# A change to a kernel

A Trainium2 kernel in Tile. Each change is traced through the code before it is run; then its result is given, and at the end why.

## The inputs

From the reference program:

~~~python
D_MODEL = 1024
BATCH = 1
SEQ = 512
DEPTH = 2
A_HEADS = 4
A_HEAD_DIM = 128
D_A = A_HEADS * A_HEAD_DIM
CHUNK = 128
B_GROUPS = 4
D_B = D_MODEL - D_A
B_CONV = 3
D_IN_AB = 2 * D_A + 3 * D_B
D_RNN = D_MODEL
LRU_HEADS = 8
LRU_HEAD_DIM = D_RNN // LRU_HEADS
C_CONV = 4
LRU_C = 8.0
N_GROUPS = 4
EXPERTS_PER_GROUP = 8
N_EXPERTS = N_GROUPS * EXPERTS_PER_GROUP
TOP_K = 2
D_EXPERT = 512
MOE_BLOCK = 128
N_EVEN = (DEPTH + 1) // 2
N_ODD = DEPTH // 2
EPS = 1e-6
CHUNK_2 = 64
Q_BLOCK = 128
NEG = -1e30
FOX_HEADS = 4
FOX_DIM = 64
DIFF_HEADS = 4
DIFF_QK = 64
DIFF_V = 2 * DIFF_QK
MLA_HEADS = 4
MLA_NOPE = 64
MLA_ROPE = 32
MLA_V = 64
MLA_Q_RANK = 256
MLA_KV_RANK = 128
ROPE_THETA = 10000.0
D_FF = 2816
CONV_W = 3
MIX_WIDTH = FOX_HEADS * FOX_DIM + DIFF_HEADS * DIFF_V + MLA_HEADS * MLA_V
IN_COLS = sum(IN_SIZES)
_drawn_inputs = setup_inputs
def setup_inputs(seed=0):
    out = dict(first_inputs(seed))
    for name, value in second_inputs(seed + 1).items():
        if name != "x":
            out[name + "_2"] = value
    return out
def setup_inputs(seed=0):
    import zlib
    import numpy as np
    out = dict(_drawn_inputs(seed))
    spreads = {}
    factors = {'c_b_a': 8.0,
     'c_b_x': 7.112,
     'moe_b_rg': 4.892,
     'diff_norm_g_2': 4.125,
     'q_norm_g_2': 8.0,
     'kv_norm_g_2': 8.0,
     'ln2_g_2': 3.183,
     'conv_b_2': 3.207}
    for name, (base, spread) in spreads.items():
        noise = np.random.default_rng([zlib.crc32(name.encode()), seed]).standard_normal(out[name].shape)
        drawn = base * np.exp(spread * noise) if base else spread * noise
        out[name] = __import__('jax').numpy.asarray(drawn.astype(out[name].dtype))
    for name, factor in factors.items():
        out[name] = (out[name] * factor).astype(out[name].dtype)
    return out
~~~

## The kernel

This version passes the check below. Parts that the changes do not touch are left out, as marked.

~~~python
import math
from contextlib import ExitStack
import numpy as np
import concourse.bass as bass
import concourse.tile as tile
from concourse import mybir
from concourse._compat import with_exitstack
F32 = mybir.dt.float32
F32R = mybir.dt.float32r
BF = mybir.dt.bfloat16
I32 = mybir.dt.int32
AF = mybir.ActivationFunctionType
OP = mybir.AluOpType
AX = mybir.AxisListType
# ... lines 15 to 17 left out
D = 1024
# ... lines 19 to 31 left out
for _l in range(2):
    _col(("mix_g", _l), 8)
    _col(("ffn_g", _l), 8)
    _col(("ln1", _l), 8)
    _col(("ln2", _l), 8)
    _col(("cw2", _l), 132)
    _col(("cb2", _l), 44)
    _col(("qg", _l), 2)
    _col(("kvg", _l), 1)
    _col(("dg", _l), 1)
    _col(("fb", _l), 1)
# ... lines 43 to 49 left out
_col("lam", 8)
_ROWS = {}
_NROW = 0
def _row(name, n):
    global _NROW
    _ROWS[name] = (_NROW, n)
# ... lines 56 to 64 stand in the diff
    global _NCON
    _CON[name] = (_NCON, n)
    _NCON += n
_con("ident", 128)
_con("tri", 128)
# ... lines 70 to 88 left out
def _constants():
# ... lines 90 to 103 left out
    def put2(name, v, rows=slice(None)):
        o, n = _CON2[name]
        a[rows, o:o + n] = v
# ... lines 107 to 111 left out
    put2("adiag", np.concatenate(
# ... lines 113 to 116 left out
    put2("trig", np.concatenate([cos, cos, -sin, sin], 0), slice(64, 128))
    for o in (0, 64):
        for r in (0, 1, 2, 3, 32, 33, 34, 35, 8):
            put2("qbias", 1.0, slice(o + r, o + r + 1))
        put2("qbias", np.arange(T)[None, :], slice(o + 9, o + 10))
        put2("kbias", np.arange(T)[None, :], slice(o + 8, o + 9))
        put2("kbias", 1.0, slice(o + 9, o + 10))
# ... lines 124 to 128 left out
def _bcast(ap, off, n):
    return bass.AP(tensor=ap.tensor, offset=ap.offset + off, ap=[[0, 128], [1, n]])
@with_exitstack
def trunk_kernel(ctx: ExitStack, tc: tile.TileContext, a, out, stop=None):
    nc = tc.nc
    V, S, G, PE, DQ = nc.vector, nc.scalar, nc.gpsimd, nc.tensor, nc.sync
    def pool(name, bufs, es=ctx):
        return es.enter_context(tc.tile_pool(name=name, bufs=bufs, reuse_waits="tile"))
    cp = pool("const", 1)
    xp = pool("xres", 1)
    nrm = pool("nrm", 1)
    actp = pool("act", 16)
    rawp = pool("raw", 3)
    ps = ctx.enter_context(tc.tile_pool(name="ps", bufs=2, space=PSUM))
    def bank(tag, name):
        return ps.tile([128, 512], F32, name=name, tag=tag, bufs={"mm": 2, "aux": 2, "att": 4}[tag])
    x = xp.tile([128, NK, T], F32, name="x")
    cols = cp.tile([128, _NCOL], F32, name="cols")
    S.dma_start(cols, a["cols"])
    con = cp.tile([128, _NCON], F32, name="con")
# ... lines 149 to 156 stand in the diff
    def col(name, i=0):
        o = _COLS[name] + i
        return cols[:, o:o + 1]
    ident = cv("ident")
    ones = cp.tile([128, 128], F32, name="ones")
    V.memset(ones, 1.0)
    mhalf = cp.tile([128, 4], F32, name="mhalf")
    V.memset(mhalf, -0.5)
    identb = cp.tile([128, 128], BF, name="identb")
    trib = cp.tile([128, 128], BF, name="trib")
# ... lines 167 to 175 stand in the diff
        lo = p.tile([128, n], F32R, name="lo", tag=tag + "l", bufs=bufs)
        with tc.high_priority(offset=AHEAD):
            S.copy(hi, src)
            V.tensor_tensor(lo, src, hi.bitcast(F32), op=OP.subtract)
        return hi, lo
    def mm3(o, wh, wl, xh, xl, first, last):
        PE.matmul(o, wh, xh, start=first, stop=False)
        PE.matmul(o, wh, xl, start=False, stop=False)
        PE.matmul(o, wl, xh, start=False, stop=last)
    def act_tile(name):
        return actp.tile([128, 512], F32R, name=name, tag="act")
    def squares(acc, k, src, last):
        if k == 0:
            S.activation(acc, src, AF.Square)
        else:
            sq = nrm.tile([128, 512], F32, name="sq", tag="sq", bufs=2)
            S.activation(sq, src, AF.Square)
            (V if k == last else G).tensor_tensor(acc, acc, sq, op=OP.add)
# ... lines 194 to 199 left out
        return nrm.tile([128, n], F32, name=name, tag=name, bufs=bufs)
    def rsqrt_mean(src, n, scale=None):
        ms = small("ms")
        if scale is None:
            V.tensor_scalar(ms, src, 1.0 / n, EPS, op0=OP.mult, op1=OP.add)
        else:
            V.scalar_tensor_tensor(ms, src, 1.0 / n, scale, op0=OP.mult, op1=OP.mult)
            V.tensor_scalar(ms, ms, EPS, None, op0=OP.add)
# ... lines 208 to 210 left out
    def row_of(rs):
# ... lines 212 to 216 left out
        rb = nrm.tile([128, 512], F32, name="rb", tag="rb", bufs=2)
        S.copy(rb, p)
        return rb
    class Norm:
        def __init__(self, gname):
            self.gname = gname
            self.hi, self.lo = [], []
            self.acc = nrm.tile([128, 512], F32, name="acc", tag="acc", bufs=2)
        def block(self, k):
            h, l = act_tile("ah"), act_tile("al")
            S.activation(h, x[:, k, :], AF.Copy, scale=col(self.gname, k))
            V.scalar_tensor_tensor(l, x[:, k, :], col(self.gname, k), h.bitcast(F32), op0=OP.mult, op1=OP.subtract)
            self.hi.append(h)
            self.lo.append(l)
            squares(self.acc, k, x[:, k, :], NK - 1)
        def done(self):
            self.rs = rsqrt_mean(token_sums(self.acc), D)
            self.rb = row_of(self.rs)
    class NormOfNorm(Norm):
# ... lines 236 to 243 left out
        def done(self):
# ... lines 245 to 247 left out
            r1 = rsqrt_mean(token_sums(self.acc), D, scale=r2)
# ... lines 249 to 253 left out
            self.rb = row_of(self.rs)
    class Route:
        def __init__(self, l):
# ... lines 257 to 261 left out
            V.tensor_tensor(self.wg, wr[:, l, :].rearrange("p (k e) -> p k e", k=NK),
                            cols[:, go:go + NK, None].to_broadcast([128, NK, 36]), op=OP.mult)
            self.lg = None
        def block(self, k):
# ... lines 266 to 271 left out
            h, l = act_tile("hh"), act_tile("hl")
# ... lines 273 to 275 left out
            self.hh.append(h)
            self.hl.append(l)
        def done(self):
            pass
    class Nothing:
        def block(self, k):
            pass
        def done(self):
            pass
    class Final:
# ... lines 286 to 290 left out
        def done(self):
            rb = row_of(rsqrt_mean(token_sums(self.acc), D))
            for k in range(NK):
                V.scalar_tensor_tensor(x[:, k, :], x[:, k, :], col(self.gname, k), rb, op0=OP.mult, op1=OP.mult)
                (DQ if k % 2 else S).dma_start(out[k], x[:, k, :])
    class Dump(Nothing):
# ... lines 297 to 308 stand in the diff
            for k0 in range(0, nk, step):
                n = min(step, nk - k0)
                wh, wl = split(wp, raw[:, o + k0 * 128:o + (k0 + n) * 128], n * 128, "w", wb)
                for k in range(n):
                    w = slice(k * 128, k * 128 + 128)
                    mm3(p, wh[:, w], wl[:, w], hi[k0 + k], lo[k0 + k], k0 + k == 0, k0 + k == nk - 1)
            evac(b, p)
    def by_token(wp, wap, hi, lo, evac):
        pb = [bank("att", "tok") for c in range(4)]
        for k in range(NK):
            if k % 4 == 0:
                raw = load(wap[:, k * 512:k * 512 + 2048], 2048)
            if k % 2 == 0:
                wh, wl = split(wp, raw[:, k % 4 * 512:k % 4 * 512 + 1024], 1024, "w", 2)
            w = slice((k % 2) * 512, (k % 2) * 512 + 512)
            for c in range(4):
                t = slice(c * 128, c * 128 + 128)
                PE.matmul(pb[c], hi[k][:, t], wh[:, w], start=k == 0, stop=False)
                PE.matmul(pb[c], lo[k][:, t], wh[:, w], start=False, stop=False)
                PE.matmul(pb[c], hi[k][:, t], wl[:, w], start=False, stop=k == NK - 1)
        for c in range(4):
            evac(c, pb[c])
    def to_x(nxt):
        def evac(b, p):
            V.tensor_tensor(x[:, b, :], x[:, b, :], p, op=OP.add)
            nxt.block(b)
        return evac
    def mixer_ab(nm, nxt):
        with ExitStack() as es:
            tp, wp, yp = pool("abt", 2, es), pool("abw", 2, es), pool("aby", 16, es)
            rowt = tp.tile([128, 1024], F32, name="rowt", bufs=1)
            S.dma_start(rowt, _bcast(a["rows"], 0, 1024))
# ... lines 341 to 353 left out
            def v_evac(c, p):
                gv = tp.tile([128, 512], F32, name="gv", tag="gv", bufs=2)
                S.activation(gv, p, AF.Gelu_apprx_tanh, scale=nm.rs[:, c:c + 1])
# ... lines 357 to 361 left out
                V.tensor_scalar(ve, mv[:, 1:2], EPS, None, op0=OP.add)
# ... lines 363 to 365 left out
                vt = tp.tile([128, 512], F32, name="vn", tag="vn", bufs=4)
                V.tensor_tensor(vt, gv, lng, op=OP.mult)
                vn.append(vt)
            def evac(b, p):
                if b < 12:
                    j, kind = divmod(b, 3)
                    z = tp.tile([128, 514], F32, name="z", tag=f"z{kind}", bufs=2)
                    V.tensor_tensor(z[:, 2:514], p, nm.rb, op=OP.mult)
                    hold[kind] = z
                    if kind == 1:
# ... lines 376 to 379 left out
                        S.activation(cc, m[:, 2:514], AF.Copy, scale=col("bcw", 3 * j + 2))
                        V.scalar_tensor_tensor(cc, m[:, 1:513], col("bcw", 3 * j + 1), cc, op0=OP.mult, op1=OP.add)
                        V.scalar_tensor_tensor(cc, m[:, 0:512], col("bcw", 3 * j), cc, op0=OP.mult, op1=OP.add)
# ... lines 383 to 386 left out
                    if b == 11:
                        by_token(wp, a["w_v"], nm.hi, nm.lo, v_evac)
                else:
                    h = b - 12
                    u = tp.tile([128, 512], F32, name="u", tag="cc", bufs=2)
                    V.tensor_tensor(u, p, nm.rb, op=OP.mult)
                    S.activation(u, u, AF.Gelu_apprx_tanh)
                    pm = bank("att", "mix")
                    for c in range(4):
                        PE.matmul(pm[:, c * 128:(c + 1) * 128], vn[c][:, h * 128:(h + 1) * 128],
                                  wst[:, h * 128:(h + 1) * 128], start=True, stop=True)
                    mt = tp.tile([128, 4, 128], F32, name="mt", tag="gv", bufs=2)
                    V.tensor_tensor(mt, pm.rearrange("p (c t) -> p c t", c=4),
# ... lines 400 to 406 stand in the diff
    def mixer_rglru(nm, nxt):
        with ExitStack() as es:
            tp, wp, yp = pool("rgt", 2, es), pool("rgw", 2, es), pool("rgy", 16, es)
            L = tp.tile([128, 8], F32, name="lamt", bufs=1)
            ab = tp.tile([128, 8], F32, name="lamab", bufs=1)
            lc = cols[:, _COLS["lam"]:_COLS["lam"] + 8]
            V.scalar_tensor_tensor(ab, lc, -1.0, lc, op0=OP.mult, op1=OP.max)
            S.activation(ab, ab, AF.Exp, scale=-1.0)
            S.activation(ab, ab, AF.Ln, bias=one_c)
            V.scalar_tensor_tensor(L, lc, 0.0, ab, op0=OP.min, op1=OP.subtract)
            V.tensor_scalar(L, L, 8.0, None, op0=OP.mult)
            nL = tp.tile([128, 8], F32, name="nlam", bufs=1)
            V.tensor_scalar(nL, L, -1.0, None, op0=OP.mult)
# ... lines 420 to 423 left out
            def recur(j0, n):
                js = list(range(j0, j0 + n))
                rr, ii, aa = {}, {}, {}
                for j in js:
                    for nme, off, dst in (("cba", 0, rr), ("cbx", 1024, ii)):
# ... lines 429 to 431 left out
                        S.activation(t, pa, AF.Sigmoid, bias=col(nme, j))
                        dst[j] = t
                for j in js:
                    A = tp.tile([128, 512], F32, name="A", tag="A", bufs=4)
                    S.activation(A, rr[j], AF.Exp, scale=L[:, j:j + 1])
                    th = rr[j]
                    S.activation(th, th, AF.Tanh, scale=nL[:, j:j + 1])
                    a2 = tp.tile([128, 512], F32, name="a2", tag="a2", bufs=2)
                    S.activation(a2, A, AF.Square)
                    V.scalar_tensor_tensor(th, a2, 1.0, th, op0=OP.add, op1=OP.mult)
                    V.tensor_tensor(ii[j], ii[j], xrs[j], op=OP.mult)
                    aa[j] = A
                for j in js:
                    S.activation(rr[j], rr[j], AF.Sqrt)
                    V.tensor_tensor(ii[j], ii[j], rr[j], op=OP.mult)
                    hseq[j] = rr[j]
                    V.tensor_tensor_scan(rr[j], aa[j], ii[j], 0.0, op0=OP.mult, op1=OP.add)
            def evac(b, p):
                j = b % 8
                if b < 8:
                    z = tp.tile([128, 515], F32, name="zr", tag="zr", bufs=2)
                    V.memset(z[:, 0:3], 0.0)
                    V.tensor_tensor(z[:, 3:515], p, nm.rb, op=OP.mult)
                    cc = tp.tile([128, 512], F32, name="xr", tag="xr", bufs=4)
                    S.activation(cc, z[:, 3:515], AF.Identity, scale=col("ccw", 4 * j + 3), bias=col("ccb", j))
                    for t in (2, 1, 0):
                        V.scalar_tensor_tensor(cc, z[:, t:t + 512], col("ccw", 4 * j + t), cc, op0=OP.mult, op1=OP.add)
# ... lines 459 to 461 left out
                else:
                    g = tp.tile([128, 512], F32, name="gt", tag="gt", bufs=2)
                    V.tensor_tensor(g, p, nm.rb, op=OP.mult)
# ... lines 465 to 470 left out
            dense(wp, a["w_c"], 16, 2, 8, nm.hi, nm.lo, evac, early=4)
            dense(wp, a["w_co"], 8, 2, 8, yh, yl, to_x(nxt))
            nxt.done()
    def moe(l, rt, nxt):
        with ExitStack() as es:
# ... lines 476 to 478 left out
            def wload(ap, only=None):
                ts = []
                for j in range(2):
                    i = nraw[0] % 11
                    nraw[0] += 1
                    t = (only or (rawp if i % 4 == 0 else wx)).tile([128, 2048], F32, name="raw", tag="raw")
                    DQ.dma_start(t, ap[:, j * 2048:j * 2048 + 2048])
                    ts.append(t)
# ... lines 487 to 494 stand in the diff
                pt = bank("aux", "lgt")
                for c in range(4):
                    PE.transpose(pt[:, c * 36:c * 36 + 36], lgT[:, c * 128:(c + 1) * 128], ident[:36, :36])
# ... lines 498 to 504 stand in the diff
                    V.tensor_reduce(mx, vals, axis=AX.X, op=OP.max)
                    cand = tp.tile([128, 4, n], F32, name="cand", tag="cand")
                    V.tensor_tensor(cand, vals, mx[:, :, None].to_broadcast([128, 4, n]), op=OP.is_equal)
                    V.scalar_tensor_tensor(cand, cand, -16.0, io, op0=OP.mult, op1=OP.add)
                    ix = tp.tile([128, 4], F32, name="ix", tag="ix")
                    V.tensor_reduce(ix, cand, axis=AX.X, op=OP.min)
                    V.tensor_tensor(oh, io2, ix[:, :, None].to_broadcast([128, 4, n]), op=OP.is_equal)
                io4, io4b, io8, io8b = (c4(cv(n)) for n in ("iota4", "iota4b", "iota8", "iota8b"))
                gl3 = L[:, :, 0:4]
# ... lines 514 to 516 left out
                V.tensor_tensor(sel.rearrange("p (c g e) -> p c g e", c=4, g=4),
                                L[:, :, 4:36].rearrange("p c (g e) -> p c g e", g=4),
                                c4(ohg)[:, :, :, None].to_broadcast([128, 4, 4, 8]), op=OP.mult)
                V.tensor_reduce(c4(es_), sel.rearrange("p (c g e) -> p c e g", c=4, g=4), axis=AX.X, op=OP.add)
                v1, v2, oh1, oh2 = sm(4, "v1"), sm(4, "v2"), sm(32, "oh1"), sm(32, "oh2")
                top(c4(es_), 8, io8, io8b, c4(oh1), v1)
                V.scalar_tensor_tensor(es_, oh1, -3e38, es_, op0=OP.mult, op1=OP.add)
                top(c4(es_), 8, io8, io8b, c4(oh2), v2)
                OH = sm(256, "OH")
                for i, o in ((0, oh1), (1, oh2)):
                    V.tensor_tensor(OH[:, i * 128:(i + 1) * 128].rearrange("p (c g e) -> p c g e", c=4, g=4),
                                    c4(o)[:, :, None, :].to_broadcast([128, 4, 4, 8]),
                                    c4(ohg)[:, :, :, None].to_broadcast([128, 4, 4, 8]), op=OP.mult)
                Cb = sm(128, "Cb", BF)
                V.tensor_tensor(Cb, OH[:, 0:128], OH[:, 128:256], op=OP.add)
# ... lines 532 to 541 left out
                V.tensor_tensor(prod.rearrange("p (q e) -> p q e", e=32), oh8,
                                cv("iota32")[:, None, :].to_broadcast([128, 8, 32]), op=OP.mult)
                V.tensor_reduce(fsid, prod.rearrange("p (q e) -> p q e", e=32), axis=AX.X, op=OP.add)
                V.tensor_tensor(prod.rearrange("p (k q) -> p k q", k=2), OH.rearrange("p (k q) -> p k q", k=2),
                                pr[:, None, 0:128].to_broadcast([128, 2, 128]), op=OP.mult)
                V.tensor_reduce(rank, prod.rearrange("p (q e) -> p q e", e=32), axis=AX.X, op=OP.add)
                V.scalar_tensor_tensor(sid, fsid, CAP / 1024.0, rank, op0=OP.mult, op1=OP.add)
                over = sm(8, "over")
                V.tensor_scalar(over, rank, float(CAP), BIG, op0=OP.is_ge, op1=OP.mult)
                V.tensor_tensor(sid, sid, over, op=OP.add)
                def rest():
                    V.tensor_tensor(fsid, fsid, rank, op=OP.add)
                    cnt, nb, end = sm(32, "cnt"), sm(32, "nb"), sm(32, "end")
                    V.tensor_copy(cnt, pr[:, 128:160])
                    V.tensor_scalar(nb, cnt, float(CAP), None, op0=OP.is_gt)
                    V.scalar_tensor_tensor(nb, cnt, float(CAP + 256), nb, op0=OP.is_gt, op1=OP.add)
                    V.tensor_tensor_scan(end, ones[:, 0:32], nb, 0.0, op0=OP.mult, op1=OP.add)
# ... lines 559 to 561 left out
                    V.tensor_tensor(c4(gd), gl3, gm[:, :, None].to_broadcast([128, 4, 4]), op=OP.subtract)
                    S.activation(gd, gd, AF.Exp)
                    V.tensor_reduce(gs_, c4(gd), axis=AX.X, op=OP.add)
# ... lines 565 to 587 left out
            def quad(base, sids, ws, slot_gate, after):
                rel = kp.tile([128, 8], F32, name="rel", tag="rel")
                V.tensor_scalar(rel, sids, base, None, op0=OP.subtract)
                P = kp.tile([128, 4, 256], F32R, name="P", tag="P", bufs=1)
# ... lines 592 to 663 left out
            def overflow():
                nb, end, novi, ge = more
# ... lines 666 to 668 left out
                with tc.For_i(0, nov, 1):
                    eb, sb, base, sc = (mp.tile([128, 1], F32, name=nm) for nm in ("eb", "sb", "base", "sc"))
# ... lines 671 to 694 left out
            for i in range(nq):
# ... lines 696 to 703 left out
                quad(256.0 * i, sid, ws, gate_of, nxt.block if i == nq - 1 else (lambda j: None))
            nxt.done()
    def attention(l, nm, nxt):
        lam_init = 0.8 - 0.6 * math.exp(-0.3 * l)
        with ExitStack() as es:
            wp, cq = pool("atw", 2, es), pool("atc", 1, es)
            mb = cq.tile([128, 768], BF, name="mb")
            trig = cq.tile([128, 512], F32, name="trig")
            S.dma_start(trig, a["con2"][:, _CON2["trig"][0]:_CON2["trig"][0] + 512])
            cb = cq.tile([128, 512], F32, name="cb")
            S.dma_start(cb, a["con2"][:, _CON2["qbias"][0]:_CON2["qbias"][0] + 512])
            cs = cq.tile([128, 8], F32, name="cs")
            S.dma_start(cs, a["con2"][:, _CON2["qsel"][0]:_CON2["qsel"][0] + 8])
            ls = cq.tile([128, 4], F32, name="ls")
            tp, qp, op_ = pool("att", 2, es), pool("atq", 1, es), pool("ato", 16, es)
            ST = {n: qp.tile([128, 512], F32R, name=n) for n in
                  ("QA1", "QA2", "KA1", "KA2", "QB1", "QB2", "KB1", "KB2")}
            c2 = tp.tile([128, 512], F32, name="c2", tag="P", bufs=3)
            S.dma_start(c2, a["con2"][:, 0:512])
            V.tensor_copy(mb[:, 0:512], c2)
            c3 = tp.tile([128, 512], F32, name="c3", tag="P", bufs=3)
            S.dma_start(c3[:, 0:256], a["con2"][:, 512:768])
            V.tensor_copy(mb[:, 512:768], c3[:, 0:256])
            kb_ = tp.tile([128, 512], F32, name="kb", tag="P", bufs=3)
# ... lines 728 to 730 left out
            lr = tp.tile([128, 512], F32, name="lr", tag="P", bufs=3)
            S.dma_start(lr[:, 0:256], _bcast(a["rows"], _ROWS["lam", l][0], 256))
            for i in range(2):
                V.scalar_tensor_tensor(lr[:, 256:320], lr[:, i * 128:i * 128 + 64], 1.0,
                                       lr[:, i * 128 + 64:i * 128 + 128],
                                       op0=OP.mult, op1=OP.mult, accum_out=ls[:, i:i + 1])
            S.activation(ls[:, 0:2], ls[:, 0:2], AF.Exp)
            V.tensor_tensor(ls[:, 2:3], ls[:, 1:2], ls[:, 0:1], op=OP.subtract)
            V.tensor_scalar(ls[:, 3:4], ls[:, 2:3], -lam_init, None, op0=OP.add)
            nlam = ls[:, 3:4]
            oh, ol = [None] * 8, [None] * 8
            Z = {}
            def zt(tag="z"):
                return qp.tile([128, 512], F32, name=tag, tag=tag, bufs={"z": 4, "dv": 4, "ff": 1}[tag])
            def stack(q, k, hq):
                for s, n in ((0, "A"), (1, "B")):
                    u, w = (slice(0, 64), slice(64, 128)) if s == 0 else (slice(64, 128), slice(0, 64))
                    q1, q2, k1, k2 = (ST[m] for m in ("Q" + n + "1", "Q" + n + "2", "K" + n + "1", "K" + n + "2"))
                    S.copy(q1[u], q[u])
                    V.tensor_tensor(q1[w], q[u], q1[u].bitcast(F32), op=OP.subtract)
                    V.tensor_copy(q2[u], q1[u].bitcast(F32))
                    V.tensor_scalar(q2[w], cb[w], cs[w, hq[s]:hq[s] + 1], None, op0=OP.mult)
                    S.copy(k1[u], k[u])
                    V.tensor_tensor(k2[u], k[u], k1[u].bitcast(F32), op=OP.subtract)
                    S.copy(k1[w], k1[u].bitcast(F32))
            def score(s, i, p, mask):
                n = max(128 * (i + 1), 256)
                c = slice(i * 128, i * 128 + 128)
                nm_ = "AB"[s]
# ... lines 760 to 772 stand in the diff
            def transp(P, i):
                pt = bank("aux", "pt")
                for kb in range(i + 1):
                    PE.transpose(pt[:, kb * 128:kb * 128 + 128], P[:, kb * 128:kb * 128 + 128], ident)
                PT = tp.tile([128, 512], F32, name="PT", tag="PT", bufs=3)
                S.copy(PT[:, 0:128 * (i + 1)], pt[:, 0:128 * (i + 1)])
                return PT
            def put_o(b, src):
                oh[b] = op_.tile([128, 512], F32R, name="oh", tag="o")
# ... lines 782 to 788 stand in the diff
                    PTs = []
# ... lines 790 to 796 stand in the diff
                        for s in range(2):
                            PE.matmul(po[s * 64:(s + 1) * 64, i * 128:n],
                                      vt[:, kb, (vo + s) * 64:(vo + s) * 64 + 64],
                                      PTs[s][:, kb * 128:kb * 128 + 128], start=kb == 0, stop=kb == i)
                put_o(b, po)
            def fox_gates():
                z = Z["ff"]
                f, g, cum = (tp.tile([4, 512], F32, name=n, tag="P", bufs=3) for n in ("f", "g", "cum"))
                fb = cols[0:4, _COLS["fb", l]:_COLS["fb", l] + 1]
                V.tensor_scalar(f, z[0:4, :], fb, None, op0=OP.add)
                V.scalar_tensor_tensor(g, f, -1.0, f, op0=OP.mult, op1=OP.max)
                S.activation(g, g, AF.Exp, scale=-1.0)
                S.activation(g, g, AF.Ln, bias=one_c[0:4])
                V.scalar_tensor_tensor(f, f, 0.0, g, op0=OP.min, op1=OP.subtract)
                V.memset(g, 1.0)
                V.tensor_tensor_scan(cum, g, f, 0.0, op0=OP.mult, op1=OP.add)
# ... lines 813 to 819 left out
            def fox_v(b, z):
                if b == 0:
                    Z["fvt"] = qp.tile([128, 4, 256], F32, name="fvt", tag="fvt", bufs=1)
                pt = bank("aux", "fvt")
                for c in range(4):
                    PE.transpose(pt[:, c * 128:c * 128 + 128], z[:, c * 128:c * 128 + 128], ident)
# ... lines 826 to 832 stand in the diff
                for i in range(4):
                    n = 128 * (i + 1)
                    Ps = []
# ... lines 836 to 842 stand in the diff
                    V.scalar_tensor_tensor(P1[:, :n], P2[:, :n], r2, P1[:, :n], op0=OP.mult, op1=OP.add)
                    PT = transp(P1, i)
                    for kb in range(i + 1):
                        PE.matmul(po[:, i * 128:n], PT[:, kb * 128:kb * 128 + 128],
                                  Z["dv", kb][:, h * 128:h * 128 + 128], start=kb == 0, stop=kb == i)
                ss = tp.tile([128, 4], F32, name="ss", tag="ss", bufs=2)
                od = tp.tile([128, 512], F32, name="od", tag="od", bufs=1)
                for i in range(4):
                    S.activation(od[:, i * 128:i * 128 + 128], po[:, i * 128:i * 128 + 128], AF.Square,
                                 accum_out=ss[:, i:i + 1])
                V.tensor_scalar(ss, ss, 1.0 / 128, EPS, op0=OP.mult, op1=OP.add)
                G.tensor_tensor(ss, ss, mhalf, op=OP.pow)
                V.tensor_tensor(od.rearrange("p (i d) -> p i d", i=4), po.rearrange("p (i d) -> p i d", i=4),
                                ss[:, :, None].to_broadcast([128, 4, 128]), op=OP.mult)
                pt = bank("aux", "odt")
                for i in range(4):
                    PE.transpose(pt[:, i * 128:i * 128 + 128], od[:, i * 128:i * 128 + 128], ident)
                ot = tp.tile([128, 512], F32, name="ot", tag="od2", bufs=1)
                V.tensor_scalar(ot, pt, col(("dg", l)), 1.0 - lam_init, op0=OP.mult, op1=OP.mult)
                put_o(2 + h, ot)
            def rope(z):
# ... lines 864 to 866 left out
                V.tensor_tensor(z[64:96], z[64:96], t[64:96], op=OP.add)
            def normed(zs, gname, n):
                acc = nrm.tile([128, 512], F32, name="acc2", tag="acc", bufs=2)
                for b, z in enumerate(zs):
                    squares(acc, b, z, b)
# ... lines 872 to 878 stand in the diff
                return parts, rs
            def mla():
                raw = load(a["w_mla"][l], 1536)
                cqs, rq = normed([Z["c", 0], Z["c", 1]], ("qg", l), 256)
                ((ch, cl),), rkv = normed([Z["c", 2]], ("kvg", l), 128)
                rqb, rkb = row_of(rq), row_of(rkv)
                wqh, wql = split(wp, raw[:, 0:1024], 1024, "w", 2)
                wk = split(wp, raw[:, 1024:1536], 512, "w", 2)
                vm = qp.tile([128, 4, 256], F32, name="vm", tag="fvt", bufs=1)
                for c in range(4):
                    p = bank("mm", "uv")
                    t = slice(c * 128, c * 128 + 128)
                    PE.matmul(p[:, :256], ch[:, t], wk[0][:, 256:512], start=True, stop=False)
                    PE.matmul(p[:, :256], cl[:, t], wk[0][:, 256:512], start=False, stop=False)
                    PE.matmul(p[:, :256], ch[:, t], wk[1][:, 256:512], start=False, stop=True)
                    S.activation(vm[:, c, :], p[:, :256], AF.Copy, scale=rkv[:, c:c + 1])
                for b in range(2):
                    qs, ks = [], []
                    for h in (2 * b, 2 * b + 1):
                        p = bank("mm", "uq")
                        for k in range(2):
# ... lines 900 to 906 stand in the diff
                        w = slice(h * 64, h * 64 + 64)
                        mm3(p[:64], wk[0][:, w], wk[1][:, w], ch, cl, True, True)
                        kt = zt()
                        V.tensor_tensor(kt[0:64], p[0:64], rkb[0:64], op=OP.mult)
                        S.copy(kt[64:96], Z["ff"][64:96])
                        ks.append(kt)
                    def sc(s, i, p, qs=qs, ks=ks):
# ... lines 914 to 926 stand in the diff
                    V.tensor_tensor(z, p, nm.rb, op=OP.mult)
                if b == 0:
                    Z["ff"] = z
                    fox_gates()
# ... lines 931 to 949 stand in the diff
            wp, tp, yp = pool("ffw", 2, es), pool("fft", 2, es), pool("ffy", 24, es)
            cw, cb = _COLS["cw2", l], _COLS["cb2", l]
            for part, (j0, j1) in enumerate(((0, 12), (12, 22))):
                ph, plo = [], []
                hold = {}
                def evac(b, p):
# ... lines 956 to 959 left out
                    V.tensor_tensor(z[:, 2:514], p, nm.rb, op=OP.mult)
                    c = tp.tile([128, 512], F32, name="c", tag="c", bufs=4)
                    S.activation(c, z[:, 2:514], AF.Identity, scale=cols[:, cw + 3 * blk + 2:cw + 3 * blk + 3],
                                 bias=cols[:, cb + blk:cb + blk + 1])
                    for t in (1, 0):
                        V.scalar_tensor_tensor(c, z[:, t:t + 512], cols[:, cw + 3 * blk + t:cw + 3 * blk + t + 1],
                                               c, op0=OP.mult, op1=OP.add)
# ... lines 967 to 969 left out
                    else:
# ... lines 971 to 975 left out
                        ph.append(h)
                        plo.append(lt)
                nj = j1 - j0
                dense(wp, a[f"w_up{part}"][l], 2 * nj, 2, 8, nm.hi, nm.lo, evac, early=0 if part else 4)
                dense(wp, a[f"w_dn{part}"][l], 8, 1, nj, ph, plo, to_x(nxt if part else Nothing()))
            nxt.done()
    makers = [lambda: Norm(("mix_g", 0)), lambda: Route(0), lambda: Norm(("mix_g", 1)), lambda: Route(1),
              lambda: NormOfNorm("final", ("ln1", 0)), lambda: Norm(("ln2", 0)), lambda: Norm(("ln1", 1)),
              lambda: Norm(("ln2", 1)), lambda: Final("final2")]
    phases = [mixer_ab, lambda r, n: moe(0, r, n), mixer_rglru, lambda r, n: moe(1, r, n),
# ... lines 986 to 994 stand in the diff
    cur.done()
    for i, f in enumerate(phases):
        nxt = makers[i + 1]() if stop is None or i < stop else Dump()
        f(cur, nxt)
        cur = nxt
        if stop == i:
            return
def pack(inp):
    f = {k: np.asarray(v) for k, v in inp.items()}
    def tform(w, order, per):
        K = w.shape[0]
        nb = len(order)
        o = np.zeros((-(-nb // per), 128, per, K // 128, 128), np.float32)
        for i, c in enumerate(order):
            blk = w[:, c] if not isinstance(c, int) else w[:, c * 128:(c + 1) * 128]
            o[i // per, :, i % per] = blk.reshape(K // 128, 128, 128).transpose(1, 0, 2)
        return o.reshape(o.shape[0], 128, per * K)
    def mform(w):
        K, N = w.shape
        return np.ascontiguousarray(w.reshape(K // 128, 128, N).transpose(1, 0, 2)).reshape(128, -1)
    A = {}
    A["xT"] = np.ascontiguousarray(f["x"][0].T).reshape(8, 128, T)
# ... lines 1017 to 1043 left out
    putc("lam", cb(f["c_lambda"][0]))
    A["cols"] = cols
    rows = np.zeros((1, _NROW), np.float32)
    def putr(name, v):
        o, n = _ROWS[name]
        rows[0, o:o + n] = v
    putr("a_ln_g", f["a_ln_g"][0])
    putr("a_ws_b", f["a_ws_b"][0].reshape(-1))
    for l in range(2):
        putr(("rb", l), np.concatenate([f["moe_b_rg"][l], f["moe_b_re"][l]]))
        putr(("lam", l), np.concatenate([f["lam_q1_2"][l], f["lam_k1_2"][l], f["lam_q2_2"][l], f["lam_k2_2"][l]]))
    A["rows"] = rows
    A["con"], A["con2"] = _constants()
    w = f["ab_w_in"][0]
    A["w_v"] = mform(w[:, 512:1024])
# ... lines 1059 to 1061 left out
    A["w_ab"] = tform(w, order + [0, 1, 2, 3], 2)
    A["wsT"] = np.ascontiguousarray(f["a_ws"][0].transpose(2, 0, 1)).reshape(128, 512)
    w = f["ab_w_out"][0]
    A["w_abo"] = tform(np.concatenate([w[512:], w[:512]], 0), list(range(8)), 2)
    A["w_c"] = tform(f["c_w_in"][0], list(range(8, 16)) + list(range(8)), 2)
    A["w_co"] = tform(f["c_w_out"][0], list(range(8)), 2)
    A["w_ax"] = np.concatenate([f[n][0].transpose(1, 0, 2).reshape(128, 1024) for n in ("c_w_a", "c_w_x")], 1)
    A["w_r"] = np.stack([mform(np.concatenate([f["moe_w_rg"][l], f["moe_w_re"][l]], 1)) for l in range(2)], 1)
    for n, k in (("wg", "moe_w_gate"), ("wu", "moe_w_up"), ("wd", "moe_w_down")):
        v = f[k]
        L, E, K, N = v.shape
        A[n] = np.ascontiguousarray(v.reshape(L, E, K // 128, 128, N).transpose(0, 1, 3, 2, 4)).reshape(L, E, 128, -1)
    off = np.cumsum([0, 256, 256, 256, 4, 512, 512, 512, 256, 128, 32])
    fq, fk, fv, ff, dq, dk, dv, cq, ckv, kr = [int(o) for o in off[:-1]]
    ar = np.arange
    sw = np.concatenate([ar(16, 32), ar(0, 16)])
    blocks = [np.concatenate([np.tile(ff + ar(4), 16), kr + ar(32), kr + sw]), fv + ar(128), fv + 128 + ar(128)]
    for b in range(2):
# ... lines 1080 to 1093 stand in the diff
            order += [j, 22 + j]
        A[f"w_up{part}"] = np.stack([tform(f["w_up_2"][l], order, 2) for l in range(2)])
        A[f"w_dn{part}"] = np.stack([tform(f["w_down_2"][l][j0 * 128:j1 * 128], list(range(8)), 1)
                                     for l in range(2)])
    return A
def kernel(**inputs):
    import concourse.bacc as _bacc
    from concourse.bass_utils import run_bass_kernel_spmd as _run
    A = {f"in_{k}": v for k, v in pack(inputs).items()}
    nc = _bacc.Bacc("TRN2", target_bir_lowering=False, num_devices=1)
    aps = {k[3:]: nc.dram_tensor(k, v.shape, mybir.dt.from_np(v.dtype), kind="ExternalInput").ap()
           for k, v in A.items()}
# ... lines 1106 to 1108 left out
    r = _run(nc, [A], core_ids=[0])
    o = r.results[0]["out_0_dram"]
    return np.ascontiguousarray(o.reshape(D, T).T)[None]
~~~

## The check

Each version is built for the chip and then run in the instruction-level simulator with its race detector on. The run must end, and the outputs must be finite and agree with the reference within bounds. A version can fail by a data race, a semaphore race, a deadlock, NaN or inf, wrong values, a read of memory that it has not written, or a refusal by the build. The simulator fills memory that was never written with NaN and refuses most reads of bytes that still belong to an earlier tile. Tile gives a tile its slot at its first write; tiles of one tag take their slots in the order in which the code first writes them, while other ready work may be reordered; a deadlock over slots is found when the kernel is built.

## Change 1, to the kernel above

~~~diff
--- before.py
+++ after.py
@@ -56,9 +56,10 @@
     _NROW += n
 _row("a_ln_g", 512)
 _row("a_ws_b", 512)
-for _l in range(2):
-    _row(("rb", _l), 36)
-    _row(("lam", _l), 256)
+_row(("rb", 0), 36)
+_row(("rb", 1), 36)
+_row(("lam", 0), 256)
+_row(("lam", 1), 256)
 _CON = {}
 _NCON = 0
 def _con(name, n):
@@ -149,8 +150,8 @@
     S.dma_start(con, a["con"])
     wr = cp.tile([128, 2, 288], F32, name="wr")
     S.dma_start(wr, a["w_r"])
-    for k in range(4):
-        DQ.dma_start(x[:, k, :], a["xT"][k])
+    rbias = cp.tile([128, 72], F32, name="rbias")
+    S.dma_start(rbias, _bcast(a["rows"], _ROWS["rb", 0][0], 72))
     def cv(name):
         o, n = _CON[name]
         return con[:, o:o + n]
@@ -167,9 +168,13 @@
     onesb = cp.tile([128, 128], BF, name="onesb")
     V.memset(onesb, 1.0)
     one_c = ones[:, 0:1]
-    def load(ap, c):
+    def load(ap, c, halves=False):
         t = rawp.tile([128, 2048], F32, name="raw", tag="raw")
-        DQ.dma_start(t[:, :c], ap)
+        if halves:
+            DQ.dma_start(t[:, :c // 2], ap[:, :c // 2])
+            DQ.dma_start(t[:, c // 2:c], ap[:, c // 2:])
+        else:
+            DQ.dma_start(t[:, :c], ap)
         return t
     def split(p, src, n, tag, bufs):
         hi = p.tile([128, n], F32R, name="hi", tag=tag + "h", bufs=bufs)
@@ -297,12 +302,12 @@
         def done(self):
             for k in range(NK):
                 DQ.dma_start(out[k], x[:, k, :])
-    def dense(wp, wap, nblk, per, nk, hi, lo, evac, wb=2, early=0):
+    def dense(wp, wap, nblk, per, nk, hi, lo, evac, wb=2, early=0, first=None):
         raw = None
         for b in range(nblk):
             if b % per == 0:
                 nb = min(per, nblk - b)
-                raw = load(wap[b // per][:, :nb * nk * 128], nb * nk * 128)
+                raw = first.pop() if first else load(wap[b // per][:, :nb * nk * 128], nb * nk * 128)
             o = (b % per) * nk * 128
             p = bank("att" if b < early else "mm", "mm")
             step = 8 if nk == 8 else 6 if nk % 6 == 0 else 5
@@ -400,7 +405,7 @@
                                     wsb[:, None, h * 128:(h + 1) * 128].to_broadcast([128, 4, 128]), op=OP.add)
                     V.tensor_tensor(u, u, mt.rearrange("p c t -> p (c t)"), op=OP.mult)
                     put_y(h, u)
-            dense(wp, a["w_ab"], 16, 2, 8, nm.hi, nm.lo, evac, early=4)
+            dense(wp, a["w_ab"], 16, 2, 8, nm.hi, nm.lo, evac, early=4, first=first)
             order = [4, 5, 6, 7, 0, 1, 2, 3]
             dense(wp, a["w_abo"], 8, 2, 8, [yh[i] for i in order], [yl[i] for i in order], to_x(nxt))
             nxt.done()
@@ -487,8 +492,6 @@
                 return ts
             with ExitStack() as e2:
                 tp = pool("mot", 2, e2)
-                rbias = tp.tile([128, 36], F32, name="rbias", bufs=1)
-                S.dma_start(rbias, _bcast(a["rows"], _ROWS["rb", l][0], 36))
                 lgT = tp.tile([36, 512], F32, name="lgT", bufs=1)
                 V.tensor_copy(lgT, rt.lg[:36])
                 rs = rsqrt_mean(token_sums(rt.acc), D)
@@ -498,7 +501,7 @@
                 L = mp.tile([128, 4, 36], F32, name="L")
                 V.tensor_tensor(L, pt[:, 0:144].rearrange("p (c e) -> p c e", c=4),
                                 rs[:, :, None].to_broadcast([128, 4, 36]), op=OP.mult)
-                V.tensor_tensor(L, L, rbias[:, None, :].to_broadcast([128, 4, 36]), op=OP.add)
+                V.tensor_tensor(L, L, rbias[:, None, l * 36:l * 36 + 36].to_broadcast([128, 4, 36]), op=OP.add)
                 def c4(t):
                     return t.rearrange("p (c n) -> p c n", c=4)
                 def top(vals, n, io, io2, oh, mx):
@@ -760,13 +763,12 @@
                 PE.matmul(p[:, :n], ST[f"Q{nm_}1"][:, c], ST[f"K{nm_}1"][:, :n], start=True, stop=False)
                 PE.matmul(p[:, :n], ST[f"Q{nm_}2"][:, c], ST[f"K{nm_}2"][:, :n], start=False, stop=False)
                 PE.matmul(p[:, c], identb, mb[:, mask:mask + 128], start=False, stop=True)
-            def softmax(p, n, scale):
+            def softmax(p, n):
                 m = tp.tile([128, 1], F32, name="m", tag="m", bufs=4)
-                V.tensor_reduce(m, p[:, :n], axis=AX.X, op=OP.max)
-                V.tensor_scalar(m, m, -scale, None, op0=OP.mult)
+                V.tensor_reduce(m, p[:, :n], axis=AX.X, op=OP.max, negate=True)
                 P = tp.tile([128, 512], F32, name="P", tag="P", bufs=3)
                 s = tp.tile([128, 1], F32, name="s", tag="s", bufs=4)
-                S.activation(P[:, :n], p[:, :n], AF.Exp, bias=m, scale=scale, accum_out=s)
+                S.activation(P[:, :n], p[:, :n], AF.Exp, bias=m, accum_out=s)
                 r = tp.tile([128, 1], F32, name="r", tag="r", bufs=4)
                 V.reciprocal(r, s)
                 return P, r
@@ -782,7 +784,7 @@
                 ol[b] = op_.tile([128, 512], F32R, name="ol", tag="o")
                 S.copy(oh[b], src)
                 V.tensor_tensor(ol[b], src, oh[b].bitcast(F32), op=OP.subtract)
-            def pair(b, sc, vt, vo, scale):
+            def pair(b, sc, vt, vo):
                 po = bank("att", "po")
                 for i in range(4):
                     n = 128 * (i + 1)
@@ -790,7 +792,7 @@
                     for s in range(2):
                         p = bank("att", "sc")
                         sc(s, i, p)
-                        P, rr = softmax(p, n, scale)
+                        P, rr = softmax(p, n)
                         V.tensor_scalar(P[:, :n], P[:, :n], rr, None, op0=OP.mult)
                         PTs.append(transp(P, i))
                     for kb in range(i + 1):
@@ -826,7 +828,7 @@
                 S.copy(Z["fvt"][:, :, b * 128:b * 128 + 128], pt.rearrange("p (c d) -> p c d", c=4))
             def fox(b):
                 stack(Z["q"], Z["k"], (2 * b, 2 * b + 1))
-                pair(b, lambda s, i, p: score(s, i, p, 0), Z["fvt"], 2 * b, 1.0)
+                pair(b, lambda s, i, p: score(s, i, p, 0), Z["fvt"], 2 * b)
             def diff(h):
                 stack(Z["q"], Z["k"], (4 + h, 4 + h))
                 po = bank("att", "pd")
@@ -836,7 +838,7 @@
                     for s in range(2):
                         p = bank("att", "sc")
                         score(s, i, p, 256 + h * 128)
-                        Ps.append(softmax(p, n, 1.0))
+                        Ps.append(softmax(p, n))
                     (P1, r1), (P2, r2) = Ps
                     V.tensor_scalar(P1[:, :n], P1[:, :n], r1, None, op0=OP.mult)
                     V.tensor_tensor(r2, r2, nlam, op=OP.mult)
@@ -872,7 +874,7 @@
                 rs = rsqrt_mean(token_sums(acc), n)
                 parts = []
                 for b, z in enumerate(zs):
-                    h, lw = act_tile("ch"), act_tile("cl")
+                    h, lw = (op_.tile([128, 512], F32R, name=m, tag="o") for m in ("ch", "cl"))
                     S.activation(h, z, AF.Copy, scale=col(gname, b))
                     V.scalar_tensor_tensor(lw, z, col(gname, b), h.bitcast(F32), op0=OP.mult, op1=OP.subtract)
                     parts.append((h, lw))
@@ -900,7 +902,7 @@
                             w = slice(k * 512 + h * 128, k * 512 + h * 128 + 128)
                             mm3(p, wqh[:, w], wql[:, w], cqs[k][0], cqs[k][1], k == 0, k == 1)
                         q = zt()
-                        V.tensor_tensor(q, p, rqb, op=OP.mult)
+                        V.scalar_tensor_tensor(q, p, 96.0 ** -0.5, rqb, op0=OP.mult, op1=OP.mult)
                         rope(q)
                         qs.append(q)
                         p = bank("mm", "uk")
@@ -914,13 +916,13 @@
                         n = 128 * (i + 1)
                         PE.matmul(p[:, :n], qs[s][0:96, i * 128:n], ks[s][0:96, :n], start=True, stop=False)
                         PE.matmul(p[:, i * 128:n], identb, mb[:, 128:256], start=False, stop=True)
-                    pair(6 + b, sc, vm, 2 * b, 96.0 ** -0.5)
+                    pair(6 + b, sc, vm, 2 * b)
             def dv_evac(c, p):
                 Z["dv", c] = d = zt("dv")
                 S.activation(d, p, AF.Copy, scale=nm.rs[:, c:c + 1])
             def evac(b, p):
                 z = zt("ff" if b == 0 else "z")
-                if b in (3, 5, 7, 9, 11, 13):
+                if b in (3, 5, 7, 9, 14, 16):
                     V.scalar_tensor_tensor(z, p, 0.125, nm.rb, op0=OP.mult, op1=OP.mult)
                     Z["q"] = z
                 else:
@@ -931,19 +933,22 @@
                     rope(z)
                 elif b < 3:
                     fox_v(b - 1, z)
-                elif b >= 15:
-                    Z["c", b - 15] = z
-                elif b % 2 == 0:
+                elif 11 <= b < 14:
+                    Z["c", b - 11] = z
+                    if b == 13:
+                        mla()
+                elif b in (4, 6, 8, 10, 15, 17):
                     Z["k"] = z
                     if b < 7:
                         fox((b - 4) // 2)
                     else:
-                        diff((b - 8) // 2)
+                        diff((b - 8) // 2 if b < 11 else (b - 11) // 2)
                 if b == 6:
                     by_token(wp, a["w_dv"][l], nm.hi, nm.lo, dv_evac)
             dense(wp, a["w_in"][l], 18, 2, 8, nm.hi, nm.lo, evac, early=4)
-            mla()
-            dense(wp, a["w_o"][l], 8, 2, 8, oh, ol, to_x(nxt))
+            for part, ks in ((0, (0, 1, 2, 3)), (1, (6, 7, 4, 5))):
+                dense(wp, a[f"w_o{part}"][l], 8, 4, 4, [oh[k] for k in ks], [ol[k] for k in ks],
+                      to_x(nxt if part else Nothing()))
             nxt.done()
     def ffn(l, nm, nxt):
         with ExitStack() as es:
@@ -986,9 +991,11 @@
               lambda r, n: attention(0, r, n), lambda r, n: ffn(0, r, n),
               lambda r, n: attention(1, r, n), lambda r, n: ffn(1, r, n)]
     cur = makers[0]()
+    first = []
     for k in range(NK):
-        if k >= 4:
-            DQ.dma_start(x[:, k, :], a["xT"][k])
+        DQ.dma_start(x[:, k, :], a["xT"][k])
+        if k == 1:
+            first.append(load(a["w_ab"][0], 2048, halves=True))
         cur.block(k)
     V.tensor_copy(identb, ident)
     V.tensor_copy(trib, cv("tri"))
@@ -1080,14 +1087,17 @@
         blocks += [fq + 128 * b + ar(128), fk + 128 * b + ar(128)]
     for h in range(4):
         blocks += [dq + 128 * h + ar(128), dk + 128 * h + ar(128)]
-    blocks += [cq + ar(128), cq + 128 + ar(128), ckv + ar(128)]
+        if h == 1:
+            blocks += [cq + ar(128), cq + 128 + ar(128), ckv + ar(128)]
     A["w_in"] = np.stack([tform(f["w_in_2"][l], blocks, 2) for l in range(2)])
     A["w_dv"] = np.stack([mform(f["w_in_2"][l][:, dv:dv + 512]) for l in range(2)])
     qc = np.concatenate([np.concatenate([96 * h + ar(96), 96 * h + 64 + sw]) for h in range(4)])
     kc = np.concatenate([128 * h + ar(64) for h in range(4)] + [128 * h + 64 + ar(64) for h in range(4)])
     A["w_mla"] = np.stack([np.concatenate([mform(f["w_uq_2"][l][:, qc]), f["w_ukv_2"][l][:, kc]], 1)
                            for l in range(2)])
-    A["w_o"] = np.stack([tform(f["w_o_2"][l], list(range(8)), 2) for l in range(2)])
+    for part, ks in ((0, (0, 1, 2, 3)), (1, (6, 7, 4, 5))):
+        rows = np.concatenate([128 * k + ar(128) for k in ks])
+        A[f"w_o{part}"] = np.stack([tform(f["w_o_2"][l][rows], list(range(8)), 4) for l in range(2)])
     for part, (j0, j1) in enumerate(((0, 12), (12, 22))):
         order = []
         for j in range(j0, j1):
~~~

### Trace

1. The hunks in order.
- `_ROWS`: both "rb" rows become adjacent, 36 + 36, followed by both "lam" rows.
- A const tile `rbias` of [128, 72] is loaded once. The early `x` loads for k < 4 go.
- `load` gains `halves`; tag "raw", 3 bufs.
- `dense` gains `first`, and `mixer_ab` passes it.
- `moe` drops its own `rbias` and reads columns `l * 36:l * 36 + 36`.
- `softmax` loses `scale` and uses `negate=True`; `pair` loses `scale`.
- `normed` takes `ch`/`cl` from `op_` tag "o" (16 bufs) instead of tag "act".
- q in `mla` is prescaled by 96^-0.5.
- `evac` in attention renumbers blocks and calls `mla()` at b == 13, inside the `w_in` dense.
- `w_o` splits into two denses with per 4, nk 4.
- The head loads all of `x` and one `w_ab` chunk. `pack` reorders the blocks and builds `w_o0` and `w_o1`.

2. Rows. "a_ln_g" is at 0 and "a_ws_b" at 512, so ("rb", 0) is at 1024 and ("rb", 1) at 1060. The 72-wide broadcast from 1024 covers exactly both. `putr` looks offsets up by name, and the "lam" read uses `_ROWS["lam", l][0]`. The `rowt` load of 0..1024 is unaffected. `S.dma_start(rbias, ...)` writes all 72 columns before `moe` reads `rbias[:, None, l * 36:l * 36 + 36]`, which is 0..36 and then 36..72. This closes.

3. Does the preloaded chunk match? `w_ab` has per 2 and K = 1024, so 2048 columns. The halves write 0:1024 and 1024:2048. At b = 0 `first.pop()` returns it; at b = 2 the list is empty and `load(wap[1])` runs. `first = []` is bound before any phase runs, and other denses get `None`. All eight `x[:, k, :]` loads now stand in the loop ahead of `cur.block(k)`. Nothing is left unwritten.

4. Softmax. m used to be max times -scale; now the reduce is asked for the negated max directly, and Exp has bias m with unit scale. For fox and diff the scale was 1.0. For mla, 96^-0.5 moves into q ahead of `rope`, which looks linear in z, though lines 864 to 866 are left out. `scalar_tensor_tensor(q, p, 96.0 ** -0.5, rqb, ...)` has one PSUM tensor input, p, and one SBUF input. The Trainium skill's PSUM page allows VectorE at most one PSUM tensor input, so this is legal.

5. Block numbering. `pack` gives 0 ff, 1-2 fv, 3-6 fox q/k, 7-10 diff heads 0 and 1, 11-13 cq, cq, ckv, 14-17 diff heads 2 and 3. In `evac`, q blocks are 3, 5, 7, 9, 14, 16; k blocks are 4, 6, 8, 10, 15, 17; `Z["c", b - 11]` fills 0, 1, 2. `diff((15 - 11) // 2)` is 2 and `diff((17 - 11) // 2)` is 3. All agree.

6. `w_o` halves. Each has K = 512 and per 4, hence [2, 128, 2048] per layer. In `dense`, nk = 4 gives step 5 and n = 4, one split of 512 columns at o = (b % 4) * 512, with `mm3` starting at k = 0 and stopping at k = 3. Rows 128·k follow the same `ks` as `oh[k]`. The local `rows` in `pack` is rebound only after `A["rows"] = rows`. `x` gets two adds, and `nxt.block` comes after the second. Values are right.

7. Is tag "o" too small? First writes in order: 8 tiles for oh/ol 0..3, 6 for ch/cl, 2 for block 6, making 16. Block 7 then needs 2 slots. The cq and ckv tiles have their last reads in the matmuls of h = 2, 3, which come before that `put_o`, so 6 slots come free for blocks 7, 4 and 5. That is 22 tiles over 16 slots with at most 16 live. By this count tag "o" does not block.

8. `mla` now runs while the `w_in` dense is unfinished. Which tiles of the dense remain live through it? `nm.hi`/`nm.lo` hold 16 "act" slots; `normed` no longer asks for any. `nm.rb` is another: `evac` reads it for every b, by `V.scalar_tensor_tensor(z, p, 0.125, nm.rb, ...)` at b = 14, 16 and `V.tensor_tensor(z, p, nm.rb, op=OP.mult)` at b = 15, 17.

9. Where does `nm.rb` live? `self.rb = row_of(self.rs)` in both Norm and NormOfNorm, and `row_of` allocates `rb = nrm.tile([128, 512], F32, name="rb", tag="rb", bufs=2)`. Then `rqb, rkb = row_of(rq), row_of(rkv)` writes two more of that tag. Three tiles, two slots: slot 0 is `nm.rb`, with reads pending at b = 14..17; slot 1 is `rqb`; `rkb` waits for one of them.

10. Can `rqb` come free first? Its reads are the q evacuations of h = 0..3. For h = 0, bank "uq" is read into q with `rqb`. Next, `V.tensor_tensor(kt[0:64], p[0:64], rkb[0:64], op=OP.mult)` needs `rkb`. Tag "z" is first written in code order q0, kt0, q1, kt1, so q1 cannot be written ahead of kt0, and kt0 waits for `rkb`. The banks agree: "mm" has 2, and uk0 and uk1 would stay held until kt0 and kt1 are written, so uq2 finds none. Reads of `rqb` for h = 1, 2, 3 never happen.

11. Can `nm.rb` come free first? That needs z of b = 14..17. Those z tiles come after kt0 in tag "z", and their "mm" banks come after uk0..uk3. Both queues stand behind kt0. The cycle is: `rkb` waits for `nm.rb` or `rqb`, and the last reads of both wait for kt0, which waits for `rkb`. In the old order `mla()` followed the whole dense, so `nm.rb` had had its last read. No reordering of ready work breaks the cycle, because both tags keep code order.

12. Remaining places. Tag "w" has 2 bufs: `wqh` and `wk` occupy both until h = 3, and b = 14's split follows in code order; this would resolve but for the cycle. Tag "raw" holds b = 12-13's chunk and `w_mla`, within 3. The bufs of `small` are left out and not judged.

13. Weighing: value, shape and bounds checks close. The one fault is three live "rb" tiles in two slots, present in `attention` of layer 0 on every schedule, and found while the kernel is built. The forecast is a deadlock over slots.

Verdict before the run: it deadlocks (chance of passing: 4 in 100).

### Result

The version deadlocked.

~~~text
DeadlockException: Deadlock detected!
Tile hi_11886 (needed by I-11888, InstTensorCopy from kernel.py::183) is waiting for a slot of tag 'wh' of pool 'atw' (bufs=2); all of that tag's slots are held by hi_11460, hi_11464.
Tile raw_12419 (needed by I-12420, InstDMACopy from kernel.py::177) is waiting for a slot of tag 'raw' (without tag= or offset=, a tile's tag is its name) of pool 'raw' (bufs=3); all of that tag's slots are held by raw_11883, raw_12114, raw_12345.
Tile rb_11458 (needed by I-11459, InstTensorCopy from kernel.py::223) is waiting for a slot of tag 'rb' (without tag= or offset=, a tile's tag is its name) of pool 'nrm' (bufs=2); all of that tag's slots are held by rb_10046, rb_11449.
Tile uk_11522 (needed by I-11523, InstMatmult from kernel.py::187) is waiting for a slot of tag 'mm' of pool 'ps' (bufs=2); all of that tag's slots are held by uk_11502, uq_11509.
If the tiles on a line above must be live at the same time, raise bufs= for their tag or give some of them another tag.
  line 1117, in kernel: with tile.TileContext(nc) as tc:
~~~

## Trying a fix

Steps 9 to 11 of the trace found this fault. `rb_11458` is `rkb`; its holders `rb_10046` and `rb_11449` are `nm.rb` and `rqb`. `uk_11522`, behind `uk_11502` and `uq_11509`, is the "mm" queue, and `hi_11886`, behind `hi_11460` and `hi_11464`, is block 14's split.

~~~diff
--- before.py
+++ after.py
@@ -214,5 +214,5 @@
         G.tensor_tensor(rs, ms, mhalf, op=OP.pow)
         return rs
-    def row_of(rs):
+    def row_of(rs, dst=None):
         dg = nrm.tile([128, 512], F32, name="dg", tag="dg", bufs=1)
         for c in range(4):
@@ -220,5 +220,5 @@
         p = bank("aux", "rsb")
         PE.matmul(p, ones, dg, start=True, stop=True)
-        rb = nrm.tile([128, 512], F32, name="rb", tag="rb", bufs=2)
+        rb = nrm.tile([128, 512], F32, name="rb", tag="rb", bufs=2) if dst is None else dst
         S.copy(rb, p)
         return rb
@@ -884,5 +884,6 @@
                 cqs, rq = normed([Z["c", 0], Z["c", 1]], ("qg", l), 256)
                 ((ch, cl),), rkv = normed([Z["c", 2]], ("kvg", l), 128)
-                rqb, rkb = row_of(rq), row_of(rkv)
+                rqb = row_of(rq)
+                rkb = row_of(rkv, tp.tile([128, 512], F32, name="rkb", tag="od2", bufs=1))
                 wqh, wql = split(wp, raw[:, 0:1024], 1024, "w", 2)
                 wk = split(wp, raw[:, 1024:1536], 512, "w", 2)
~~~

`rkb` takes the one slot of tag "od2", which only `ot` in `diff` uses among the printed lines. `diff(1)` comes before `mla` and `diff(2)` after it, so the slot is free in between. Two "rb" tiles remain live, and no SBUF is added. What could still fail is a second fault that the deadlock hid: a count in left-out lines, or a wrong value. By the trace's counts that is unlikely. Chance of passing: 88 in 100.

The patched version passed the check.

The run confirms that the "rb" count was the fault and that no second fault stood behind it; the patched version was not run on a chip. The patch cures the fault and keeps the whole change. It adds two waits over the shared slot: `rkb` waits for the last read of `ot` from `diff(1)`, and `ot` of `diff(2)` waits for the last read of `rkb`. `bufs=3` for tag "rb" in `row_of` is another place, untried, with 2 KiB more per partition.

## Why change 1 failed

A tile keeps its slot until its last use, here a read, so a tag needs as many slots as it has tiles live at once. The rule comes from the code's `bufs` and the check's slot order. Before the change, `mla()` stood after the whole `w_in` dense, and `nm.rb` had had its last read when `row_of` ran again.

On a chip. The build stops while the instructions are being ordered, so no program exists and nothing reaches a chip.

The trace in hindsight. The forecast of the first run was right. Steps 8, 9 and 11 decide it, with the "z" order in step 10.

Step 10 is false in "uk0 and uk1 would stay held until kt0 and kt1 are written, so uq2 finds none": uk_11502 and uq_11509 hold "mm", and uk_11522 waits, as the step's own "z" order implies. The second bank belongs to the second head's q, and its uk never gets one.

Step 12 counts "raw" as `mla` loads `w_mla`, not as it stands at the stop. There raw_11883, raw_12114 and raw_12345, likely later chunks loaded ahead, hold all three slots while raw_12419 waits. That follows from the stop and is no second fault. Its "wh" remark fits the message.

Step 4 leaned on the left-out part of `rope`. The patched version keeps the prescaled q and the new block order and passes, so the value checks of steps 2 to 6 are borne out within the check's bounds, and step 7's count builds.

To carry over. When a call is moved into a loop that still reads a pooled tile, count that tile among the live ones of its tag, together with the tiles the call takes, and check whether any holder's last read can come without waiting, directly or through another tag's order, for the tile that waits for the slot.
